# A change to a kernel

A Trainium2 kernel in raw Bass. Each change is traced through the code before it is run; then its result is given, and at the end why.

## The inputs

From the reference program:

~~~python
D_MODEL = 1024
BATCH = 1
SEQ = 256
DEPTH = 1
MLA_HEADS = 8
MLA_Q_RANK = 384
MLA_KV_RANK = 256
MLA_NOPE = 64
MLA_ROPE = 32
MLA_V = 64
MLA_SCALE = 1.0 / math.sqrt(MLA_NOPE + MLA_ROPE)
ROPE_THETA = 10000.0
FOX_HEADS = 8
FOX_DIM = 64
FOX_SCALE = 1.0 / math.sqrt(FOX_DIM)
D_FF = 2816
CONV_WIDTH = 3
BLOCK_Q = 128
EPS = 1e-6
N_ADA = 6
IN_SPLITS = (
    MLA_Q_RANK,
    MLA_KV_RANK,
    MLA_ROPE,
    FOX_HEADS * FOX_DIM,
    FOX_HEADS * FOX_DIM,
    FOX_HEADS * FOX_DIM,
    FOX_HEADS,
    D_MODEL,
    D_MODEL,
)
D_IN = sum(IN_SPLITS)
IN_OFFSETS = tuple(int(v) for v in np.cumsum(IN_SPLITS)[:-1])
DEPTH_2 = 2
N_MIXERS = 2
DIFF_HEADS = 8
DIFF_HEAD_DIM = D_MODEL // DIFF_HEADS // 2
MOBA_HEADS = 16
MOBA_HEAD_DIM = D_MODEL // MOBA_HEADS
MOBA_BLOCK = 256
MOBA_TOPK = 3
D_FF_2 = 4 * D_MODEL
Q_BLOCK = 128
MOBA_Q_CHUNK = 32
RMS_EPS = 1e-6
NEG_INF = -1e30
N_DIFF_LAYERS = (DEPTH_2 + N_MIXERS - 1) // N_MIXERS
_drawn_inputs = setup_inputs
def setup_inputs(seed=0):
    out = dict(first_inputs(seed))
    for name, value in second_inputs(seed + 1).items():
        if name != "x":
            out[name + "_2"] = value
    return out
def setup_inputs(seed=0):
    import zlib
    import numpy as np
    out = dict(_drawn_inputs(seed))
    spreads = {}
    factors = {'b_ada': 3.546,
     'norm_mix_g': 2.904,
     'q_norm_g': 8.0,
     'kv_norm_g': 3.516,
     'conv_b': 8.0,
     'diff_subln_2': 3.583,
     'mlp_norm_2': 2.708,
     'final_norm_2': 2.737}
    for name, (base, spread) in spreads.items():
        noise = np.random.default_rng([zlib.crc32(name.encode()), seed]).standard_normal(out[name].shape)
        drawn = base * np.exp(spread * noise) if base else spread * noise
        out[name] = __import__('jax').numpy.asarray(drawn.astype(out[name].dtype))
    for name, factor in factors.items():
        out[name] = (out[name] * factor).astype(out[name].dtype)
    return out
~~~

## The kernel

This version passes the check below. Parts that the changes do not touch are left out, as marked.

~~~python
import math
from contextlib import ExitStack
import numpy as np
import concourse.bass as bass
from concourse import mybir
from concourse.alu_op_type import AluOpType as ALU
F32 = mybir.dt.float32
F32R = mybir.dt.float32r
I32 = mybir.dt.int32
ACT = mybir.ActivationFunctionType
T = 256
D = 1024
CH = 2048
EPS = 1e-6
NEG = -1e30
BIG = 3e38
MLA_SCALE = 1.0 / math.sqrt(96.0)
SCALE64 = 0.125
LAM_INIT = 0.8 - 0.6 * math.exp(0.0)
TWO_PI = 2.0 * math.pi
MAGIC = 12582912.0
C1 = 6.28125
C2 = float(np.float32(np.round((TWO_PI - C1) * 2.0**18) / 2.0**18))
C3 = float(np.float32(TWO_PI - C1 - C2))
RAW = 4
HL = 3
COLS = {}
def _columns():
    at = 0
    for name, n in [
        ("c", 8), ("b_ada", 48), ("norm_mix_g", 8), ("norm_ffn_g", 8), ("norm_final_g", 8),
        ("q_norm_g", 3), ("kv_norm_g", 2), ("conv_w", 132), ("conv_b", 44), ("attn_norm", 16),
        ("mlp_norm", 16), ("final_norm", 8), ("subln", 1), ("b_forget", 1), ("invf", 1), ("sgn", 1),
        ("eps", 1), ("m1", 8), ("m2", 8), ("m3", 1), ("m4", 1), ("pick", 1),
    ]:
        COLS[name] = at
        at += n
    return at
NCOL = _columns()
QKV_ORDER = (0, 4, 1, 5, 8, 2, 6, 9, 3, 7, 10, 11)
# ... lines 41 to 59 left out
USED = {"uq": 1536}
def stream_order():
    order = weight_order()
    items = [("w", n) + order[n] for n in range(2)]
    late = [("ada", cb, kk) for cb in range(2, 6) for kk in range(4)]
    after = [3, 5, 7, 10, 13, 14, 15, 16, 17, 18, 19, 21] + [n for n in range(len(order)) if order[n][0] == "down"][1:5]
    for n in range(2, len(order)):
        items.append(("w", n) + order[n])
        if n in after:
            items.append(late.pop(0))
    return items
ORDER = weight_order()
ITEMS = stream_order()
NUMBER = {key: n for n, key in enumerate(ORDER)}
ITEM_OF = {it[1]: i for i, it in enumerate(ITEMS) if it[0] == "w"}
MORE_FROM = NUMBER[("out", 0)]
def place(n):
    if n < MORE_FROM:
        return n % HL
    return (HL, *((MORE_FROM - HL + i) % HL for i in range(HL)))[(n - MORE_FROM) % (HL + 1)]
def chunk_before(n):
    return n - HL - (n > MORE_FROM)
PARTS = [(k, t) for k in range(2) for t in range(8)]
LAST_PARTS = [(k, 2 * c + t) for k, c in ((0, 0), (0, 1), (0, 2), (1, 0), (1, 1), (1, 2), (0, 3), (1, 3)) for t in range(2)]
FIRST = NUMBER[("first", 3)]
def stages():
    out = []
    emit = lambda *s: out.append(s)
    st = {"next": 0, "have": -1, "done": -1, "banks": [0, 1, 2, 3], "at": 0}
    late_sums, chores, post = [], [], []
    def load(i):
        emit("load", i)
    def ensure(n):
        while st["next"] < len(ITEMS) and st["have"] < n:
            i = st["next"]
            it = ITEMS[i]
            if it[0] == "ada":
                cb, kk = it[1], it[2]
                if kk == 0:
                    while late_sums:
                        ada_sum(late_sums.pop(0)[1])
                emit("ada", i, cb, kk)
                if kk == 3:
                    late_sums.append((st["done"] + 2, cb))
            else:
                emit("weights", i, it[1], (0, 1))
                st["have"] = it[1]
            taken(i)
    def taken(i):
        st["next"] = i + 1
        if i + RAW < len(ITEMS):
            load(i + RAW)
    def ada_sum(cb):
        emit("ada_sum", cb, bank())
    def bank():
        b = st["banks"][st["at"] % len(st["banks"])]
        st["at"] += 1
        return b
    def refill(n):
        if late_sums and late_sums[0][0] <= n:
            ada_sum(late_sums.pop(0)[1])
        ensure(n + HL + (n + HL + 1 >= MORE_FROM))
        if chores:
            chores.pop(0)()
    heads = {"all": [], "scored": 0, "scaled": 0, "turned": 0, "valued": 0, "projected": 0}
    def middle():
        hs = heads["all"]
        scaled, turned, scored = heads["scaled"], heads["turned"], heads["scored"]
        if heads["valued"] < turned and heads["ready"](heads["valued"]):
            emit("values", hs[heads["valued"]])
            if hs[heads["valued"]][0] == "diff" and hs[heads["valued"]][1] % 2 == 1:
                g = hs[heads["valued"]][1] // 2
                post.extend([("sub_squares", g), ("sub_sums", g), ("sub_rows", g), ("sub_out", g)])
            heads["valued"] += 1
        if post:
            emit(*post.pop(0))
        if turned < scaled and turned - heads["valued"] < 2:
            emit("turn", hs[turned])
# ... lines 138 to 141 left out
    def after():
        if post:
            emit(*post.pop(0))
        if heads["scaled"] < heads["scored"]:
            emit("scale", heads["all"][heads["scaled"]])
            heads["scaled"] += 1
    def advance():
        middle()
        after()
    def flush():
        while heads["valued"] < len(heads["all"]) or post:
            advance()
    def rows(key, src, pairs=1, mid=True, fill=True, evac=None, between=None):
        n = NUMBER[key]
        ensure(n)
        for pr in range(pairs):
            b = bank()
            emit("rows", n, src, b, pr, 0)
            if pr == 0 and mid:
# ... lines 161 to 164 left out
            if pr == pairs - 1:
                st["done"] = n
            evac(n, b, pr)
        after()
        if fill:
            refill(n)
    def tokens(key, src, evac):
        n = NUMBER[key]
        ensure(n)
        b = bank()
        emit("tokens", n, src, b, 0)
        middle()
        emit("tokens", n, src, b, 1)
        st["done"] = n
        evac(n, b)
        after()
        refill(n)
    def together(keys, src, evac, before=None):
# ... lines 183 to 185 left out
        bs = [bank() for _ in keys]
# ... lines 187 to 206 left out
    def total(name, b=None):
        b = bank() if b is None else b
        emit("total", name, b)
        return b
# ... lines 211 to 222 left out
    def weigh(s):
        emit("weights", s, s, (0, 1))
        st["have"] = s
        taken(s)
    def tiles(s):
        for i in (2 * s, 2 * s + 1):
            emit("mix_tile", i)
            emit("mix_split", i)
# ... lines 231 to 261 left out
    emit("kv_squares")
    st["at"] = 0
    chores += [
        lambda: emit("forget_in"), lambda: (emit("forget_log"), emit("turn_key")), lambda: emit("forget_sum"),
# ... lines 266 to 268 left out
    refill(2)
    heads["ready"] = lambda i: NUMBER[("ukv", 0)] <= st["done"]
    latent = {}
    def latent_sums():
        for name in ("q", "kv"):
            latent[name] = total(name)
        ensure(6)
    def latent_rows():
        for name in ("q", "kv"):
            emit("spread", name, latent[name])
            emit("copy_rms", name, latent[name])
        emit("apply_q")
        emit("apply_kv")
# ... lines 282 to 284 left out
    def ev_uq_rope(n, b, pr):
        emit("ev_uq_rope", n, b, pr)
        if pr == 1:
            chores.append(lambda: emit("copy_rope"))
# ... lines 289 to 296 left out
    for pr in range(2):
        b = bank()
        emit("rows", n, "kv", b, pr, 0)
        emit("rows", n, "kv", b, pr, 1)
        emit("ev_heads", n, b, pr, "KM", 4 * pr)
    for half in range(2):
        b = bank()
        emit("ukv_values", n, b, half)
        emit("ev_vm", n, b, half)
    st["done"] = n
    after()
    refill(n)
    st["banks"] = [0, 1, 2]
    heads["all"] += [("fox", 2), ("fox", 3)] + [("mla", i) for i in range(4)]
    for g in range(8):
        rows(("in", 9 + g), "mix", evac=lambda n, b, pr, g=g: emit("ev_gate", n, b, g))
    while ("values", ("fox", 3)) not in out:
        advance()
    for i in range(4):
        n = NUMBER[("o", i)]
        ensure(n)
        emit("gates", i)
        bs = []
        for part in (1, 0):
            if i == 0 and part == 0:
                flush()
                st["banks"] = [0, 1, 2, 3]
            b = bank()
            bs.append(b)
            for nt in range(2):
                if i == 0 and part == 1:
                    advance()
                emit("o_rows", n, i, b, part, nt)
        st["done"] = n
        emit("gated", n, i, *bs)
        refill(n)
    emit("lambda")
    def ev_out(n, b, i):
        emit("ev_out", n, b, i)
        emit("square", "ffn", i)
    together([("out", 0), ("out", 1)], "y", ev_out)
    rows(("out", 2), "y", fill=False, evac=lambda n, b, pr: ev_out(n, b, 2))
    emit("ffn_gain")
    def ev_ffn_norm(n, b, pr):
        ev_out(n, b, 3)
        b = total("ffn")
        emit("spread", "ffn", b)
        emit("apply_ffn", b)
    rows(("out", 3), "y", evac=ev_ffn_norm)
    pending = []
    def ev_up(n, b, j):
        emit("ev_up", n, b, j)
        while pending:
            emit("up_gate", pending.pop(0))
    for i in range(11):
        if i == 0:
            pending.append(0)
            def ev_first(n, b, c):
                emit("ev_up", n, b, c)
                if c == 1:
                    while pending:
                        emit("up_gate", pending.pop(0))
            together([("up", 0), ("up", 1)], "ffn", ev_first)
            pending.append(1)
        else:
            rows(("up", 2 * i), "ffn", evac=lambda n, b, pr, j=2 * i: ev_up(n, b, j))
            pending.append(2 * i)
            def ev_second(n, b, pr, j=2 * i + 1):
                ev_up(n, b, j)
                if j == 21:
                    emit("up_gate", 21)
# ... lines 368 to 372 left out
            emit("down", n, "down", i - 1, 11)
            st["done"] = n
            refill(n)
    n = NUMBER[("down", 10)]
    ensure(n)
    emit("down", n, "down", 10, 11)
    st["done"] = n
    for i in range(4):
        emit("ev_down", i)
# ... lines 382 to 384 left out
    for layer in range(2):
# ... lines 386 to 388 left out
        heads.update(all=[], scored=0, scaled=0, turned=0, valued=0)
# ... lines 390 to 392 left out
        def norm_on_the_way(k):
            if k == 6:
                total(a, 3)
                refill(NUMBER[(f"qkv{layer}", 0)] - 1)
            elif k == 8:
                emit("spread", a, 3)
                emit("copy_rms", a, 3)
# ... lines 400 to 415 left out
                def ev_v(n, b, c=c):
                    emit("ev_v", n, b, layer, c - 8)
                    have_v.append(c - 8)
                tokens(key, a, ev_v)
        def have_tile(k):
            if kind == "diff":
                return ("sub_out", k // 2) in out
            return ("values", ("moba", k)) in out
        def tiles_arrive(k):
            if k == 8:
                return
            if k:
                advance()
            while not have_tile(k):
                advance()
        def ev_add(n, b, i):
            emit("ev_add", n, b, f"out{layer}", i)
            emit("gain", m, i)
            emit("square", m, i)
# ... lines 435 to 438 left out
        st.update(banks=[0, 1, 2, 3], at=3)
        rows((f"out{layer}", 3), f"o{layer}", fill=False, evac=lambda n, b, pr: ev_add(n, b, 3))
        def second_on_the_way(k):
            if k == 5:
                st["mb"] = total(m)
                refill(NUMBER[(f"out{layer}", 3)])
            elif k == 8:
                emit("spread", m, st["mb"])
                emit("copy_rms", m, st["mb"])
        pending = []
        def ev_ff1(n, b, i, last=False):
            emit("ev_ff1", n, b, layer, i)
            while pending:
                emit("ff1_square", layer, pending.pop(0))
            if last:
                emit("ff1_square", layer, i)
        pending.append(0)
        def ev_first_two(n, b, c):
            if c == 0:
                emit("ev_ff1", n, b, layer, 0)
            else:
                ev_ff1(n, b, 1)
        together([(f"ff1{layer}", 0), (f"ff1{layer}", 1)], m, ev_first_two, second_on_the_way)
        pending.append(1)
        for i in range(2, 16):
# ... lines 464 to 468 left out
            emit("down", n, f"ff2{layer}", i - 2, 16)
            st["done"] = n
            refill(n)
        for i in (14, 15):
            n = NUMBER[(f"ff2{layer}", i)]
            ensure(n)
            emit("down", n, f"ff2{layer}", i, 16)
            st["done"] = n
            if i == 14:
                refill(n)
# ... lines 479 to 494 left out
class Marks:
    def __init__(self, nc, ctx):
        self.nc, self.ctx = nc, ctx
        self.sems, self.at, self.count = {}, {}, {}
    def up(self, name, key, by=1):
        if name not in self.sems:
            self.sems[name] = self.ctx.enter_context(self.nc.semaphore(name))
        self.count[name] = self.count.get(name, 0) + by
        self.at[name, key] = self.count[name]
        return self.sems[name], by
class On:
    def __init__(self, engine, marks):
        self.engine, self.marks, self.seen = engine, marks, {}
    def wait_ge(self, name, key):
        value = self.marks.at.get((name, key), 0)
        if value > self.seen.get(name, 0):
            self.seen[name] = value
            self.engine.wait_ge(self.marks.sems[name], value)
class Count:
    def then_inc(self, sem, by):
        return self
    def wait_ge(self, sem, value):
        return self
    def same(self, *args, **kwargs):
        return self
    matmul = transpose = activation = tensor_tensor = tensor_scalar = scalar_tensor_tensor = same
    tensor_tensor_reduce = tensor_tensor_scan = tensor_copy = reciprocal = memset = dma_start = same
def build(nc, wall, wada, smalls, pos, xt, masks, lam4, alibi8, alibi16, out):
    ctx = ExitStack()
    with ctx:
        _build(nc, ctx, wall, wada, smalls, pos, xt, masks, lam4, alibi8, alibi16, out)
def _build(nc, ctx, wall, wada, smalls, pos, xt, masks, lam4, alibi8, alibi16, out):
    def sb(name, shape, dt=F32):
        return ctx.enter_context(nc.sbuf_tensor(name, shape, dt))
    raw = [sb(f"raw{i}", [128, CH]) for i in range(RAW)]
    whi = [sb(f"whi{i}", [128, CH], F32R) for i in range(HL)]
    wlo = [sb(f"wlo{i}", [128, CH], F32R) for i in range(HL)]
    X = sb("X", [128, 8, T])
    Hh = sb("Hh", [128, 8, T], F32R)
    Hl = sb("Hl", [128, 8, T], F32R)
    Oh = sb("Oh", [128, 8, T], F32R)
    Ol = sb("Ol", [128, 8, T], F32R)
    QM = sb("QM", [128, 8, T])
    KM = sb("KM", [128, 8, T])
    with ExitStack() as first:
        QF, KF = (first.enter_context(nc.sbuf_tensor(name, [128, 8, T], F32)) for name in ("QF", "KF"))
    whi.append(sb("whi3", [128, CH], F32R))
    wlo.append(sb("wlo3", [128, CH], F32R))
    V = sb("V", [128, 2, 1024])
    GA = sb("GA", [128, 16, T])
    ACC = sb("ACC", [128, 1024])
    SQ = sb("SQ", [128, 4, T])
    COS = sb("COS", [128, T])
    SIN = sb("SIN", [128, T])
    PB = sb("PB", [128, 4, 384])
    PT = sb("PT", [128, 4, 384])
    TT = sb("TT", [128, 2, T])
    RB = sb("RB", [128, 2, T])
    ID = sb("ID", [128, 128])
    TRI = sb("TRI", [128, T])
    ONES = sb("ONES", [128, 128])
    SM = sb("SM", [128, NCOL])
    ADA = sb("ADA", [128, 48])
    GS = sb("GS", [128, 16])
    CA = sb("CA", [128, 8])
    GC = sb("GC", [128, 8])
    ST = sb("ST", [128, 10])
    RS = sb("RS", [128, 8])
    NM = sb("NM", [128, 8])
    LM = sb("LM", [128, 6])
    SW = sb("SW", [128, 1])
    LV = sb("LV", [128, 256])
    PS = ctx.enter_context(nc.psum_tensor("PS", [128, 8, 512], F32))
    def col(name, i=0, n=1, p0=0, p1=128):
        return SM[p0:p1, COLS[name] + i:COLS[name] + i + n]
    def whole(x):
        return x[:, :, :].rearrange("p a b -> p (a b)")
    def pair(x, a):
        return x[:, a:a + 2, :].rearrange("p j t -> p (j t)")
    def two(b):
        return PS[:, b, :].rearrange("p (j t) -> p j t", j=2)
    def f32(ap):
        return ap.bitcast(F32)
    PBf, PTf = whole(PB), whole(PT)
    posi = TT[:, 0, :].bitcast(I32)
    ANG = PTf[:, 0:256]
    FK = V[:, 0, 0:256]
    VF, VM = V[:, :, 512:1024], V[:, :, 0:512]
    first_ada = [raw[2][:, :], raw[3][:, :]] + [whole(x) for x in (KM, QF, KF, V, GA[:, 0:8], GA[:, 8:16])]
    sum2, sq2 = PBf[:, 512:1024], PTf[:, 1024:1536]
    TILES = {"QF": QF, "KF": KF, "QM": QM, "KM": KM}
    OB = 3
    def latent(k):
        return PBf[:, k * T:(k + 1) * T]
    RMS = {"x": (0, 0), "q": (2, 1), "kv": (0, 0), "ffn": (0, None), "a1": (0, 0), "m0": (2, 0), "m1": (2, 0), "end": (0, None)}
    DIM = {"q": 384, "kv": 256}
    FOLDED = ("a0", "a1", "m0", "m1")
    def rms(name):
        at = RMS[name][0]
        return ST[:, at:at + 2]
    def gain(name, k):
        if name == "a0":
            return GC[:, k:k + 1]
        if name == "a1":
            return col("attn_norm", 8 + k)
        return col("mlp_norm", 8 * int(name[1]) + k)
    def taken(name):
        return NUMBER[{"a0": ("up", 21), "a1": ("ff10", 15), "m0": ("qkv0", 11), "m1": ("qkv1", 11)}[name]]
    def slots(head):
        s = 2 * (head[1] % 2)
        return s, s + 1
    def bias(head, j):
        if head[0] in ("fox", "mla"):
            return TRI[:, :]
        return GA[:, head[1], :] if head[0] == "diff" else GA[:, 2 * head[1] + j, :]
    def score_scale(head):
        return MLA_SCALE if head[0] == "mla" else SCALE64
    def out_tile(head):
        return 4 + head[1] if head[0] == "fox" else head[1]
    def split_key(src, k):
        return {"kv": ("lat", 3 + k), "y": ("y", k // 2), "o0": ("o0", k // 2)}.get(src, (src, k))
    def hidden_key(kind, i, k):
        return (kind, 2 * i + k) if kind == "down" else (kind, i)
    def hidden_free(kind, i):
        if i >= 4:
            return NUMBER[(kind, i - 4)]
        return NUMBER[("o", 3)] if kind == "down" else NUMBER[("out" + kind[3], 3)]
    def heads_free(head):
        return NUMBER[{"fox": ("ukv", 0), "mla": ("ukv", 0), "diff": ("down", 10), "moba": ("ff20", 15)}[head[0]]]
    def half_cols(n, half):
        return slice(half * CH // 2, min(USED.get(ORDER[n][0], CH), (half + 1) * CH // 2))
    STEPS = stages()
    marks = Marks(nc, ctx)
    up = marks.up
    def sync(e):
        on = On(e, marks)
        e.dma_start(SM[:, :], smalls).then_inc(*up("d_small", 0, 16))
        e.dma_start(X[:, :, :], xt).then_inc(*up("d_x", 0, 16))
        def load(i):
            slot, it = i % RAW, ITEMS[i]
            if i in (2, 3):
                on.wait_ge("t_arow", 0)
            elif i >= RAW:
                was = ITEMS[i - RAW]
                if was[0] == "w":
                    on.wait_ge("v_wlo", (was[1], 1))
                else:
                    on.wait_ge("v_ada", ("late", was[1], 2 * was[2] + 1))
            if it[0] == "ada":
                e.dma_start(raw[slot][:, :], wada[it[1] * 4 + it[2]]).then_inc(*up(f"d_raw{slot}", i, 16))
            else:
                n = USED.get(it[2], CH)
                e.dma_start(raw[slot][:, 0:n], wall[it[1]][:, 0:n]).then_inc(*up(f"d_raw{slot}", i, 16))
# ... lines 648 to 667 left out
    def gpsimd(e):
        e.memset(ONES[:, :], 1.0).then_inc(*up("g_ones", 0))
    def tensor(e):
        on = On(e, marks)
        free = {}
        def bank(b):
            if b in free:
                on.wait_ge(*free[b])
        def weights_there(n, last):
            on.wait_ge("a_whi", (n, (last - 1) // (CH // 2)))
            on.wait_ge("v_wlo", (n, (last - 1) // (CH // 2)))
        def split_there(key):
            on.wait_ge("a_xhi", key)
            on.wait_ge("v_xlo", key)
        def three(dst, wh, wl, a, b, start, stop, share=False):
            e.matmul(dst, wh, a, start=start, stop=False, skip_group_check=share)
            e.matmul(dst, wh, b, start=False, stop=False, skip_group_check=share)
            return e.matmul(dst, wl, a, start=False, stop=stop, skip_group_check=share)
        def sums(b, c0, tiles, name):
            for i, tile in enumerate(tiles):
                if callable(tile):
                    tile = tile()
                for half in range(2):
                    m = e.matmul(
                        PS[:, b, c0 + half:c0 + half + 1], tile[:, half * 128:half * 128 + 128], ONES[:, 0:1],
                        start=i == 0 and half == 0, stop=i == len(tiles) - 1, skip_group_check=True)
            m.then_inc(*up("t_sq", name))
        def spread(b, c0, src, n):
            for h in range(n):
                m = e.transpose(
                    PS[:, b, c0 + 128 * h:c0 + 128 * h + 128], src[:, h:h + 1].to_broadcast([128, 128]), ID[:, :])
            return m
        def features(n, src):
            hi, lo = (Oh, Ol) if src in ("lat", "kv", "o0", "o1") else (Hh, Hl)
            if src == "lat":
                return hi, lo, 3, 512, 0
            if src == "kv":
                return hi, lo, 2, 1024, 3
            return hi, lo, 8, 256, 0
        for step, *a in STEPS:
# ... lines 708 to 715 left out
                    def second_pair():
                        on.wait_ge("v_sq", ("x", 1))
                        return SQ[:, 2, :]
# ... lines 719 to 733 left out
                    def last_squares():
                        on.wait_ge("a_sq", (name, 3))
                        return SQ[:, 0, :]
                    on.wait_ge("v_sq", (name, 2))
                    sums(b, 0, [SQ[:, 2, :], SQ[:, 3, :], last_squares, SQ[:, 1, :]], name)
            elif step == "spread":
                name, b = a
                on.wait_ge("d_id", 0)
                if name == "a0":
                    on.wait_ge("v_r", "both")
# ... lines 744 to 748 left out
            elif step == "copy_rms":
                free[a[1]] = ("a_rb", a[0])
            elif step == "ada_rows":
                p, half = a
                on.wait_ge("a_c", 0)
                if half == 0:
                    bank(4 + p % 2)
                on.wait_ge(f"d_ada{2 * p + half}", 0)
                for q in range(4):
                    m = e.matmul(
                        PS[32 * q:32 * q + 32, 4 + p % 2, :],
                        CA[:, 4 * half + q:4 * half + q + 1].to_broadcast([128, 32]),
                        first_ada[2 * p + half][:, q * 512:q * 512 + 512], start=half == 0, stop=half == 1)
                if half == 1:
                    m.then_inc(*up("t_arow", p))
                    free[4 + p % 2] = ("a_arow", p)
            elif step == "ada_columns":
                p, = a
                on.wait_ge("a_arow", p)
                on.wait_ge("d_small", 0)
                bank(6 + p % 2)
                for q in range(4):
                    at = (p % 2) * 512 + q * 128
                    m = e.matmul(PS[:, 6 + p % 2, q:q + 1], PBf[:, at:at + 128], col("pick"), start=True, stop=True)
                m.then_inc(*up("t_ada", ("first", p)))
                free[6 + p % 2] = ("v_adab", ("first", p))
            elif step == "ada_sum":
                cb, b = a
                on.wait_ge("v_ada", ("late", cb, 7))
                bank(b)
                for j in range(8):
                    m = e.matmul(
                        PS[:, b, j:j + 1], ACC[:, j * 128:(j + 1) * 128], ONES[:, 0:1], start=True, stop=True)
                m.then_inc(*up("t_ada", ("late", cb)))
                free[b] = ("v_adab", ("late", cb))
            elif step == "slice":
                s, parts = a
                for k, t in parts:
                    at, key = k * 1024 + t * 128, ("mix", 2 * s + k)
                    weights_there(s, at + 128)
                    split_there(key)
                    m = three(
                        PS[:, t // 2, (t % 2) * T:(t % 2) * T + T], whi[place(s)][:, at:at + 128],
                        wlo[place(s)][:, at:at + 128], Hh[:, 2 * s + k, :], Hl[:, 2 * s + k, :],
                        s == 0 and k == 0 and t % 2 == 0, s == 3 and k == 1, True)
                    if k == 1 and t % 2 == 1 and (s == 3 or t == 7):
                        m.then_inc(*up("t_mm", (s, t // 2)))
                        marks.at["t_mm", s] = marks.at["t_mm", (s, t // 2)]
            elif step == "part":
                n, src, b, k = a
                hi, lo, _, _, _ = features(n, src)
                key, slot = split_key(src, k), place(n)
                for nt in range(2):
                    at = k * 256 + nt * 128
                    wh, wl = whi[slot][:, at:at + 128], wlo[slot][:, at:at + 128]
                    dst = PS[:, b, nt * T:nt * T + T]
                    bank(b)
                    weights_there(n, at + 128)
                    on.wait_ge("a_xhi", key)
                    e.matmul(dst, wh, hi[:, k, :], start=k == 0 and nt == 0, stop=False, skip_group_check=True)
                    e.matmul(dst, wl, hi[:, k, :], start=False, stop=False, skip_group_check=True)
                    on.wait_ge("v_xlo", key)
                    m = e.matmul(dst, wh, lo[:, k, :], start=False, stop=k == 7, skip_group_check=True)
                if k == 7:
                    m.then_inc(*up("t_mm", (n, 0)))
                    marks.at["t_mm", n] = marks.at["t_mm", (n, 0)]
            elif step == "rows":
# ... lines 816 to 818 left out
                if nt == 0:
                    bank(b)
                for k in range(kts):
                    at = k * ncols + (2 * pr + nt) * 128
# ... lines 823 to 830 left out
            elif step == "tokens":
                n, src, b, half = a
                slot = place(n)
                if half == 0:
                    bank(b)
                for k in range(8):
                    weights_there(n, k * 256 + 256)
# ... lines 838 to 923 left out
            elif step == "scores":
                head, = a
                kind, i = head
                for j, slot in enumerate(slots(head)):
# ... lines 928 to 947 left out
                    e.matmul(PS[:, b, 0:128], q[:, 0:128], k[:, 0:128], start=True, stop=True)
                    e.matmul(PS[:, b, 128:384], q[:, 128:256], k[:, 0:256], start=True, stop=True).then_inc(
                        *up("t_s", (head, slot)))
                    free[b] = ("v_s", (head, slot))
            elif step == "turn":
                head, = a
                on.wait_ge("d_id", 0)
                for slot in slots(head)[:1 if head[0] == "diff" else 2]:
                    b = 6 + slot % 2
# ... lines 957 to 962 left out
            elif step == "values":
                head, = a
                kind, i = head
                for j, slot in enumerate(slots(head)[:1 if kind == "diff" else 2]):
# ... lines 967 to 981 left out
                    e.matmul(dst[:, 0:256], v[:, 0, :], PT[:, slot, 0:256], start=True, stop=False)
                    e.matmul(dst[:, 128:256], v[:, 1, :], PT[:, slot, 256:384], start=False, stop=True).then_inc(
                        *up("t_o", (head, slot)))
                if kind == "diff":
# ... lines 986 to 1001 left out
    def scalar(e):
        on = On(e, marks)
        x_at = {k: ("d_x", 0) for k in range(8)}
        sq_free, rb_free, tt_free, pt_free = {}, {}, {}, {}
        def is_free(held, *at):
            for i in at:
                if i in held:
                    on.wait_ge(*held[i])
        e.dma_start(posi, pos).then_inc(*up("d_pos", 0, 16))
        e.dma_start(ID[:, :], masks[:, 0:128]).then_inc(*up("d_id", 0, 16))
        e.dma_start(TRI[:, :], masks[:, 128:384]).then_inc(*up("d_tri", 0, 16))
        e.dma_start(LV[:, :], lam4).then_inc(*up("d_lam", 0, 16))
        for step, *a in STEPS:
# ... lines 1015 to 1024 left out
            elif step == "silu_c":
                on.wait_ge("d_small", 0)
                e.activation(CA[:, :], col("c", 0, 8), ACT.Silu).then_inc(*up("a_c", 0))
                e.activation(ST[:, 8:9], col("eps"), ACT.Sqrt)
            elif step == "root_table":
# ... lines 1030 to 1055 left out
            elif step == "total":
                name, b = a
                if name == "a0":
                    on.wait_ge("t_sq", "both")
                    e.activation(ST[:, 4:6], PS[:, b, 0:2], ACT.Sqrt, bias=col("eps"), scale=1.0 / D).then_inc(
                        *up("a_sqrt", name))
                    on.wait_ge("v_r", "second")
                    e.activation(ST[:, 0:2], ST[:, 0:2], ACT.Sqrt, bias=col("eps")).then_inc(*up("a_sqrt", "both"))
                else:
                    on.wait_ge("t_sq", name)
                    e.activation(
                        rms(name), PS[:, b, 0:2], ACT.Sqrt, bias=col("eps"), scale=1.0 / DIM.get(name, D)).then_inc(
                        *up("a_sqrt", name))
                sq_free.update({i: ("t_sq", name) for i in range(4)})
# ... lines 1070 to 1081 left out
            elif step == "mix_tile":
# ... lines 1083 to 1085 left out
                is_free(tt_free, i % 2)
                e.activation(TT[:, i % 2, :], QM[:, i, :], ACT.Identity, scale=GS[:, i:i + 1], bias=ADA[:, i:i + 1]).then_inc(
                    *up("a_x", i))
            elif step == "mix_split":
# ... lines 1090 to 1112 left out
            elif step == "apply_ffn":
                on.wait_ge("t_mm", NUMBER[("out", 3)])
                for k in range(8):
                    on.wait_ge("v_nrm", ("ffn", k))
                    e.activation(Hh[:, k, :], TT[:, k % 2, :], ACT.Identity, bias=ADA[:, 24 + k:25 + k]).then_inc(
                        *up("a_xhi", ("ffn", k)))
                rb_free[0] = ("v_nrm", ("ffn", 7))
# ... lines 1120 to 1126 left out
            elif step == "final_squares":
# ... lines 1128 to 1134 left out
                for j in range(2):
                    on.wait_ge(*x_at[2 * i + j])
                    e.activation(
                        (sq2 if i else sum2)[:, j * T:j * T + T], X[:, 2 * i + j, :], ACT.Square,
                        scale=col("norm_final_g", 2 * i + j)).then_inc(*up("a_sq", ("final", i, j)))
            elif step == "ev_cq":
                n, b = a
# ... lines 1142 to 1239 left out
            elif step == "sub_sums":
                g, = a
                on.wait_ge("t_sq", ("sub", g))
                e.activation(ST[:, 6:10], PS[:, 7, 0:4], ACT.Sqrt, bias=col("eps"), scale=1.0 / 128).then_inc(
                    *up("a_sqrt", ("sub", g)))
            elif step == "sub_out":
# ... lines 1246 to 1314 left out
            elif step == "final_gains":
                for k in (2 * a[0], 2 * a[0] + 1):
                    on.wait_ge(*x_at[k])
                    e.activation(QM[:, k, :], X[:, k, :], ACT.Copy, scale=col("final_norm", k)).then_inc(
                        *up("a_x", ("end", k)))
            elif step == "finish":
# ... lines 1321 to 1323 left out
    def vector(e):
        on = On(e, marks)
        x_at = {k: ("d_x", 0) for k in range(8)}
        tt_free, pb_free = {}, {}
        def is_free(held, *at):
            for i in at:
                if i in held:
                    on.wait_ge(*held[i])
        def low(dst, src, hi, key):
            on.wait_ge("a_xhi", key)
            e.tensor_tensor(dst, src, f32(hi), ALU.subtract).then_inc(*up("v_xlo", key))
        def root_over(dst, name):
            on.wait_ge("a_sqrt", name)
            e.reciprocal(dst, dst).then_inc(*up("v_rec", name))
        def trig_there():
            on.wait_ge("a_sin", 0)
            on.wait_ge("v_rope", "signs")
        for step, *a in STEPS:
# ... lines 1342 to 1350 left out
                    e.tensor_tensor(
                        wlo[place(n)][:, c], raw[i % RAW][:, c], f32(whi[place(n)][:, c]), ALU.subtract).then_inc(
                        *up("v_wlo", (n, half)))
            elif step == "ada_columns":
                p, = a
                on.wait_ge("t_ada", ("first", p))
                on.wait_ge("d_small", 0)
                for at, c in ((2 * p, 0), (8 + 2 * p, 2)):
                    m = e.tensor_tensor(
                        ADA[:, at:at + 2], PS[:, 6 + p % 2, c:c + 2], col("b_ada", at, 2), ALU.add)
                m.then_inc(*up("v_adab", ("first", p)))
                on.wait_ge("v_adab", ("first", p))
                e.scalar_tensor_tensor(
                    GS[:, 2 * p:2 * p + 2], ADA[:, 8 + 2 * p:10 + 2 * p], 1.0, col("norm_mix_g", 2 * p, 2),
                    ALU.add, ALU.mult).then_inc(*up("v_gs", p))
            elif step == "ada":
                i, cb, kk = a
                for half in range(2):
                    k = 2 * kk + half
                    src = raw[i % RAW][:, half * 1024:(half + 1) * 1024]
                    on.wait_ge(f"d_raw{i % RAW}", i)
                    if k == 0:
                        on.wait_ge("a_c", 0)
                        if cb > 2:
                            on.wait_ge("t_ada", ("late", cb - 1))
                        e.tensor_scalar(ACC[:, :], src, CA[:, 0:1], None, ALU.mult).then_inc(*up("v_ada", ("late", cb, k)))
                    else:
                        on.wait_ge("v_ada", ("late", cb, k - 1))
                        e.scalar_tensor_tensor(ACC[:, :], src, CA[:, k:k + 1], ACC[:, :], ALU.mult, ALU.add).then_inc(
                            *up("v_ada", ("late", cb, k)))
            elif step == "ada_sum":
                cb, b = a
                on.wait_ge("t_ada", ("late", cb))
                on.wait_ge("d_small", 0)
                e.tensor_tensor(ADA[:, cb * 8:(cb + 1) * 8], PS[:, b, 0:8], col("b_ada", cb * 8, 8), ALU.add).then_inc(
                    *up("v_adab", ("late", cb)))
            elif step == "positions":
                on.wait_ge("d_pos", 0)
                e.tensor_copy(ANG, posi).then_inc(*up("v_rope", "positions"))
            elif step == "angles":
                on.wait_ge("v_rope", "positions")
                on.wait_ge("d_small", 0)
                e.tensor_scalar(ANG, ANG, col("invf"), None, ALU.mult).then_inc(*up("v_rope", "angles"))
                on.wait_ge("v_rope", "angles")
                ks, rs = PTf[:, 256:512], PTf[:, 512:768]
                kc, rc = PTf[:, 768:1024], PTf[:, 1024:1280]
                e.tensor_scalar(kc, ANG, 1.0 / TWO_PI, 0.25, ALU.mult, ALU.add).then_inc(*up("v_rope", "c0"))
                e.tensor_scalar(ks, ANG, 1.0 / TWO_PI, MAGIC, ALU.mult, ALU.add).then_inc(*up("v_rope", "s0"))
                on.wait_ge("v_rope", "c0")
                e.tensor_scalar(kc, kc, MAGIC, None, ALU.add).then_inc(*up("v_rope", "c1"))
                on.wait_ge("v_rope", "s0")
                e.tensor_scalar(ks, ks, MAGIC, None, ALU.subtract).then_inc(*up("v_rope", "s1"))
                on.wait_ge("v_rope", "c1")
                e.tensor_scalar(kc, kc, MAGIC, None, ALU.subtract).then_inc(*up("v_rope", "c2"))
                on.wait_ge("v_rope", "s1")
                e.scalar_tensor_tensor(rs, ks, -C1, ANG, ALU.mult, ALU.add).then_inc(*up("v_rope", "s2"))
                on.wait_ge("v_rope", "c2")
                e.scalar_tensor_tensor(rc, kc, -C1, ANG, ALU.mult, ALU.add).then_inc(*up("v_rope", "c3"))
                on.wait_ge("v_rope", "s2")
                e.scalar_tensor_tensor(rs, ks, -C2, rs, ALU.mult, ALU.add).then_inc(*up("v_rope", "s3"))
# ... lines 1411 to 1422 left out
            elif step == "signs":
                on.wait_ge("a_sin", 1)
                e.tensor_scalar(SIN[:, :], SIN[:, :], col("sgn"), None, ALU.mult).then_inc(*up("v_rope", "signs"))
            elif step == "final_gain":
                on.wait_ge("d_small", 0)
                e.tensor_tensor(GC[:, :], col("norm_final_g", 0, 8), col("attn_norm", 0, 8), ALU.mult)
            elif step == "x_squares":
                on.wait_ge("d_x", 0)
# ... lines 1431 to 1483 left out
            elif step == "ffn_gain":
                on.wait_ge("v_adab", ("late", 4))
                e.scalar_tensor_tensor(
                    GS[:, 8:16], ADA[:, 32:40], 1.0, col("norm_ffn_g", 0, 8), ALU.add, ALU.mult).then_inc(
                    *up("v_gs", "ffn"))
            elif step == "apply_ffn":
                b, = a
                on.wait_ge("t_row", "ffn")
                on.wait_ge("v_gs", "ffn")
                on.wait_ge("v_adab", ("late", 3))
                on.wait_ge("t_mm", NUMBER[("out", 3)])
                for k in range(9):
# ... lines 1496 to 1523 left out
            elif step == "residual":
                k, = a
                on.wait_ge("a_rb", "a0")
                e.scalar_tensor_tensor(
                    X[:, k, :], X[:, k, :], col("norm_final_g", k), RB[:, 1, :], ALU.mult, ALU.mult).then_inc(
                    *up("v_x", ("res", k)))
                x_at[k] = ("v_x", ("res", k))
            elif step == "forget_in":
# ... lines 1532 to 1534 left out
                trig_there()
                e.tensor_scalar(z, FK[0:16, :], col("b_forget", 0, 1, 0, 16), None, ALU.add).then_inc(*up("v_f", "z"))
                on.wait_ge("v_f", "z")
                e.scalar_tensor_tensor(az, z, -1.0, z, ALU.mult, ALU.max).then_inc(*up("v_f", "in"))
            elif step == "forget_sum":
# ... lines 1540 to 1545 left out
                on.wait_ge("v_f", "sum")
                e.tensor_scalar(rf, fc, col("m3", 0, 1, 0, 16), col("m4", 0, 1, 0, 16), ALU.mult, ALU.add).then_inc(
                    *up("v_f", "keys"))
            elif step == "turn_key":
# ... lines 1550 to 1574 left out
                e.tensor_tensor(gf, PS[:, b0, :], gf, ALU.mult).then_inc(*up("v_y", (i, 0)))
                on.wait_ge("t_mm", (n, 0))
                e.tensor_tensor(gm, PS[:, b1, :], gm, ALU.mult).then_inc(*up("v_y", (i, 1)))
                on.wait_ge("v_y", (i, 1))
                e.tensor_tensor(gm, gm, gf, ALU.add).then_inc(*up("v_y", (i, 2)))
                low(pair(Hl, 2 * i), gm, pair(Hh, 2 * i), ("y", i))
            elif step == "lambda":
# ... lines 1582 to 1588 left out
                e.scalar_tensor_tensor(LM[:, 4:5], LM[:, 2:3], LAM_INIT, LM[:, 3:4], ALU.add, ALU.subtract).then_inc(
                    *up("v_lam", "lambda"))
                e.tensor_scalar(SW[:, :], col("subln"), 1.0 - LAM_INIT, None, ALU.mult).then_inc(*up("v_lam", "gain"))
            elif step == "scores":
                head, = a
# ... lines 1594 to 1661 left out
            elif step in ("ev_out", "ev_down"):
                if step == "ev_out":
                    n, b, i = a
                    on.wait_ge("t_mm", (n, 0))
                    on.wait_ge("v_adab", ("late", 2))
                    gate, name = 16, "out"
                else:
                    i, = a
                    n, b = NUMBER[("down", 10)], 4 + i
                    on.wait_ge("t_mm", (n, i))
                    on.wait_ge("v_adab", ("late", 5))
                    gate, name = 40, "down"
                for j in range(2):
# ... lines 1675 to 1744 left out
def _tiles(w, cols):
    k = w.shape[0] // 128
    return w[:, cols].reshape(k, 128, len(cols)).transpose(1, 0, 2).reshape(128, k * len(cols))
def _chunks(a):
# ... lines 1749 to 1752 left out
    cols_in = np.concatenate([cq, np.tile(ff, 8), kr, kr[sw], ckv, fk, fq, fv, gm, gf])
# ... lines 1754 to 1756 left out
    up = np.concatenate([np.concatenate([r(128) + 128 * j, 2816 + r(128) + 128 * j]) for j in range(22)])
# ... lines 1758 to 1782 left out
def _slopes(n):
    return np.array([2.0 ** (-8.0 * (h + 1) / n) for h in range(n)], dtype=np.float32)
def _alibi(n):
    dist = (128 + np.arange(128)[:, None] - np.arange(256)[None, :]).astype(np.float32)
    t = -_slopes(n)[None, :, None] * dist[:, None, :] / np.float32(SCALE64)
    return np.where(dist[:, None, :] >= 0, t, np.float32(NEG)).astype(np.float32)
def _smalls(a):
    def tiles(v):
        return np.asarray(v).reshape(-1, 128).T
# ... lines 1792 to 1796 left out
    parts = [
# ... lines 1798 to 1800 left out
        np.tile(a["b_forget"][0], 16)[:, None], inv[p % 16][:, None].astype(np.float32),
# ... lines 1802 to 1806 left out
def _layout(a):
# ... lines 1808 to 1813 left out
    return {
# ... lines 1815 to 1817 left out
        "pos": np.tile(a["positions"], (128, 1)),
        "xt": a["x"][0].T.reshape(8, 128, 256).transpose(1, 0, 2),
        "masks": masks.astype(np.float32),
        "lam4": np.tile(a["diff_lambda_2"][0].reshape(1, 256), (128, 1)),
# ... lines 1822 to 1824 left out
def kernel(**inputs):
    import concourse.bacc as _bacc
    from concourse.bass_utils import run_bass_kernel_spmd as _run
    a = {k: np.asarray(v) for k, v in inputs.items()}
    arrays = {k: np.ascontiguousarray(v) for k, v in _layout(a).items()}
    nc = _bacc.Bacc("TRN2", target_bir_lowering=False, num_devices=1)
    aps = [nc.dram_tensor(k, v.shape, mybir.dt.from_np(v.dtype), kind="ExternalInput").ap() for k, v in arrays.items()]
    o = nc.dram_tensor("out", (128, 8, 256), F32, kind="ExternalOutput").ap()
    build(nc, *aps, o)
    r = _run(nc, [arrays], core_ids=[0])
    y = r.results[0]["out"]
    return np.ascontiguousarray(y.transpose(1, 0, 2).reshape(1024, 256).T).reshape(1, 256, 1024)
~~~

## The check

Each version is built for the chip and then run in the instruction-level simulator with its race detector on. The run must end, and the outputs must be finite and agree with the reference within bounds. A version can fail by a data race, a semaphore race, a deadlock, NaN or inf, wrong values, a read of memory that it has not written, or a refusal by the build. The simulator fills memory that was never written with NaN and refuses most reads of bytes that still belong to an earlier tile.

## Change 1, to the kernel above

~~~diff
--- before.py
+++ after.py
@@ -110,7 +110,8 @@
         if i + RAW < len(ITEMS):
             load(i + RAW)
     def ada_sum(cb):
-        emit("ada_sum", cb, bank())
+        for half in range(2):
+            emit("ada_sum", cb, half, bank())
     def bank():
         b = st["banks"][st["at"] % len(st["banks"])]
         st["at"] += 1
@@ -517,7 +518,7 @@
         return self
     def same(self, *args, **kwargs):
         return self
-    matmul = transpose = activation = tensor_tensor = tensor_scalar = scalar_tensor_tensor = same
+    matmul = transpose = tensor_reduce = activation = tensor_tensor = tensor_scalar = scalar_tensor_tensor = same
     tensor_tensor_reduce = tensor_tensor_scan = tensor_copy = reciprocal = memset = dma_start = same
 def build(nc, wall, wada, smalls, pos, xt, masks, lam4, alibi8, alibi16, out):
     ctx = ExitStack()
@@ -773,14 +774,15 @@
                 m.then_inc(*up("t_ada", ("first", p)))
                 free[6 + p % 2] = ("v_adab", ("first", p))
             elif step == "ada_sum":
-                cb, b = a
+                cb, half, b = a
                 on.wait_ge("v_ada", ("late", cb, 7))
+                on.wait_ge("d_id", 0)
                 bank(b)
-                for j in range(8):
-                    m = e.matmul(
-                        PS[:, b, j:j + 1], ACC[:, j * 128:(j + 1) * 128], ONES[:, 0:1], start=True, stop=True)
-                m.then_inc(*up("t_ada", ("late", cb)))
-                free[b] = ("v_adab", ("late", cb))
+                for j in range(4):
+                    at = (4 * half + j) * 128
+                    m = e.transpose(PS[:, b, j * 128:j * 128 + 128], ACC[:, at:at + 128], ID[:, :])
+                m.then_inc(*up("t_ada", ("late", cb, half)))
+                free[b] = ("v_asum", (cb, half))
             elif step == "slice":
                 s, parts = a
                 for k, t in parts:
@@ -1372,18 +1374,24 @@
                     if k == 0:
                         on.wait_ge("a_c", 0)
                         if cb > 2:
-                            on.wait_ge("t_ada", ("late", cb - 1))
+                            on.wait_ge("t_ada", ("late", cb - 1, 1))
                         e.tensor_scalar(ACC[:, :], src, CA[:, 0:1], None, ALU.mult).then_inc(*up("v_ada", ("late", cb, k)))
                     else:
                         on.wait_ge("v_ada", ("late", cb, k - 1))
                         e.scalar_tensor_tensor(ACC[:, :], src, CA[:, k:k + 1], ACC[:, :], ALU.mult, ALU.add).then_inc(
                             *up("v_ada", ("late", cb, k)))
             elif step == "ada_sum":
-                cb, b = a
-                on.wait_ge("t_ada", ("late", cb))
+                cb, half, b = a
+                on.wait_ge("t_ada", ("late", cb, half))
+                at = cb * 8 + 4 * half
+                e.tensor_reduce(
+                    ADA[:, at:at + 4], PS[:, b, :].rearrange("p (j t) -> p j t", j=4), mybir.AxisListType.X, ALU.add).then_inc(
+                    *up("v_asum", (cb, half)))
                 on.wait_ge("d_small", 0)
-                e.tensor_tensor(ADA[:, cb * 8:(cb + 1) * 8], PS[:, b, 0:8], col("b_ada", cb * 8, 8), ALU.add).then_inc(
-                    *up("v_adab", ("late", cb)))
+                on.wait_ge("v_asum", (cb, half))
+                m = e.tensor_tensor(ADA[:, at:at + 4], ADA[:, at:at + 4], col("b_ada", at, 4), ALU.add)
+                if half == 1:
+                    m.then_inc(*up("v_adab", ("late", cb)))
             elif step == "positions":
                 on.wait_ge("d_pos", 0)
                 e.tensor_copy(ANG, posi).then_inc(*up("v_rope", "positions"))
~~~

### Trace

1. The diff, hunk by hunk.
- `ada_sum(cb)` emits two steps and calls `bank()` twice per cb instead of once.
- `Count` gains `tensor_reduce`.
- Tensor `ada_sum`: eight ones-matmuls become four transposes per half, of `ACC` through `ID`, filling 512 columns of bank b. `t_ada` keys become `("late", cb, half)`, and `free[b]` becomes `("v_asum", (cb, half))`.
- Vector `ada`: the wait before `ACC` is rewritten names `("late", cb - 1, 1)`.
- Vector `ada_sum`: a reduce writes `ADA[:, at:at + 4]`, an in-place bias add follows, and `v_adab` is raised only at half 1.

2. Is the arithmetic the same? The transpose puts `ACC[t, at + p]` at `PS[p, j*128 + t]`. The reduce over the innermost axis, length 128, gives the sum over t for partition p. The old matmul with `ONES[:, 0:1]` gave the same sum. Half 0 covers tiles 0..3 and half 1 tiles 4..7; for cb=2 they land in ADA columns 16..19 and 20..23. The values agree.

3. Are the operands legal? Four times 128 fp32 is 2048 bytes, one bank. `ACC`, `ID` and PSUM are fp32. Vector reads one PSUM tensor. `ID` is loaded by the scalar queue, and `on.wait_ge("d_id", 0)` stands before the transposes. The positional order of `tensor_reduce` is not printed, so nothing is claimed from it.

4. Is `ACC` kept until both halves are read? The first write of cb=3 waits on `("late", cb - 1, 1)`, raised by the last transpose of half 1. The Trainium skill, on the tensor engine, says MATMULs complete in program order, so half 0 is also done. This closes. A reader of the old key `("late", cb)` in an omitted line would get 0 from `marks.at.get` and not wait; no printed line is such a reader.

5. Does the Vector chain hold? The reduce raises `v_asum`, `on.wait_ge("v_asum", (cb, half))` follows, then the add reads and writes ADA. The half 0 add has no increment; the half 1 add raises `v_adab` later on the same engine, whose queue is FIFO. In between stand the half 1 reduce and a wait on its completion. The bank is released by `v_asum`, after its only PSUM reader. This closes.

6. What does the second `bank()` call do to the rotation? `st["banks"][st["at"] % len(st["banks"])]` is safe only while simultaneously live banks differ. `rows` and `tokens` call `evac` before `refill`, so a sum issued in `refill` meets no open group of theirs. The delicate place is the `o` loop: at i=0, part 1 takes a bank from `[0, 1, 2]`, then `flush()` runs, `st["banks"] = [0, 1, 2, 3]` is set, and part 0 takes the next one. With A as the count at entry, the banks are A % 3 and (A+1) % 4. They coincide when A mod 12 is 3, 4 or 5.

7. What is A? `st["at"] = 0` comes at `kv_squares`. `weight_order` is left out, but sizes fix much of it. Input columns: 384+64+64+256+1536+2048 = 4352, that is 17 chunks of 256. Four make up `first`, and `("in", 9 + g)` takes eight, which leaves in 4..8: three row chunks (fk's rest, fq) and two token chunks (fv). `USED` 1536 = 3*512 gives uq two chunks of two pairs; `ukv` prints four `bank()` calls; the latent totals take two; the gates take eight. Without ada sums: 3+2+4+4+2+8 = 23.

8. How many ada sums fall before o0? Numbers: first 0..3, eight chunks 4..11, gates 12..19, o 20..23, out 24. The ada items of cb=2 follow w3, w5, w7, w10. The last is taken in `refill(8)`, threshold 10, and summed in `refill(10)`. Those of cb=3 follow w13..w16; the last is taken in `refill(14)`, and the cb=4 kk=0 item after w17 flushes the sum in `refill(15)`. The cb=4 kk=3 item after w21 is taken in `refill(19)`, threshold 21, so its sum comes in `refill(21)`, after o0. Two sums lie before.

9. Before the change: A = 23+2 = 25, banks 25 % 3 = 1 and 26 % 4 = 2, distinct, which fits the passing kernel. After: A = 23+4 = 27, banks 27 % 3 = 0 and 28 % 4 = 0. Both products of o0 are given bank 0. Nothing printed in `flush`, `advance` or `after` calls `bank()`.

10. Does a wait save the shared bank? `gated` on Vector reads `PS[:, b0, :]`, and only then `on.wait_ge("t_mm", (n, 0))` and `PS[:, b1, :]`. It therefore expects part 0 possibly still running while b0 is read. The tensor side's part 0 calls for its bank through `free`. Where the release of an o bank is registered is left out. If it is entered at the `gated` step, as `copy_rms` does for its bank, it comes after both parts in program order, and part 0 writes bank 0 with no order against Vector's read. If it is entered inside `o_rows` with `("v_y", (i, 0))`, part 0 would wait for the read and the collision would be harmless. `gated` being emitted only after both parts favours the former.

11. What follows in the former case? TensorE writes bank 0 for part 0 while Vector's read of part 1 waits at most on part 1's matmuls. The Trainium skill's PSUM page says two engines on the same bank and quadrant at once collide, with wrong reads. The values would also be wrong, since part 1's sum is overwritten, but the unordered pair is met first.

12. Other rotations: later o tiles take consecutive counts modulo 4, and their pairs differ. At i=1 the cb=4 sum takes two banks after `gated` is emitted, and they are protected if `free` is set there. cb=5's sum falls in the up/down loop, whose banks release per evacuation; part of that loop is left out.

13. Weighing: the transposes, reduce and waits close. The extra two `bank()` calls before o0 move its pair from banks 1 and 2 to bank 0 twice. The forecast is a data race between o0's second product and Vector's read of the first; wrong values would be the same fault seen later. The open point is the hidden `free` entry, with the count reconstructed from sizes.

Verdict before the run: it fails with a data race (chance of passing: 27 in 100).

### Result

The version failed with a data race.

~~~text
PsumBankConflict: PSUM bank conflict (core 0): DVE READ(PS) and the earlier PE WRITE(PS) both use PSUM bank 0, partitions 0-31, and nothing orders them: the earlier instruction is PE instruction #1204 and engine DVE is only synchronized with PE instructions through #1180.
Prior Instruction I-5555 :  PE Matmult out=[dt.float32@PS_set+256:[[4096, 128], [1, 256]]] in=[dt.float32r@Oh_set+768:[[2048, 128], [1, 256]], dt.float32r@wlo2_set+896:[[2048, 128], [1, 128]]] start_tensor_calc=False stop_tensor_calc=True tile_size=(128, 128) tile_position=(0, 0)  update:S[t_mm]++1
Current Instruction I-2464 : DVE TensorTensor wait:S[a_sg]>=1 out=[dt.float32@GA_set+2048:[[4096, 128], [1, 512]]] in=[dt.float32@PS_set:[[4096, 128], [1, 512]], dt.float32@GA_set+2048:[[4096, 128], [1, 512]]] op=AluOpType.mult  update:S[v_y]++1
~~~

## Trying a fix

Steps 9 and 10 found this: PE's Matmult into PS+256 is o0's part 0, DVE's TensorTensor reads part 1, both in bank 0. The second `bank()` per sum caused it. One bank for both halves, guarded by `v_asum`, restores every later rotation, not only o0's.

~~~diff
--- before.py
+++ after.py
@@ -111,6 +111,7 @@
             load(i + RAW)
     def ada_sum(cb):
+        b = bank()
         for half in range(2):
-            emit("ada_sum", cb, half, bank())
+            emit("ada_sum", cb, half, b)
     def bank():
         b = st["banks"][st["at"] % len(st["banks"])]
~~~

Each sum again advances the rotation once, so o0 gets banks 1 and 2, as in the passing kernel. Half 1's transposes wait, through `free[b]`, for half 0's reduce, the only reader of that bank; the reduce needs only half 0's transposes, so no cycle arises. The sums of cb=2 and cb=3 precede the reported fault, so `tensor_reduce` was already reached there. What remains is a hidden reader of the unsignalled half 0 add, or a value mismatch. Chance of passing: 88 in 100.

The patched version passed the check.

The run confirms that one bank per sum removes the reported conflict; the patched version was not run on a chip. The patch cures the pair in this program and keeps the transposes and the reduce. It gives up a second bank, so half 1's transposes wait for half 0's reduce. The `o` loop, where `st["banks"]` grows while `st["at"]` runs on, still relies on its count and could be mended too. That the rotation equals the passing kernel's follows from the diffs, since each sum again calls `bank()` once; that o0 gets banks 1 and 2 rests on the recount, and so partly on left-out lines.

## Why change 1 failed

Two consecutive `bank()` calls are not sure to give different banks when the list changes length between them while `st["at"]` runs on. In the `o` loop both products of o0 are needed at once, and the list changes length between their calls. Before the change only the count protected them: `25 % 3 = 1` and `26 % 4 = 2`, a recount that rests partly on left-out lines.

A chip would be harmed (not run): part 0 can overwrite part 1's sum before Vector has read it. The Trainium skill's PSUM page also makes a PE write at the same time as a Vector read of one bank and quadrant a hardware error, mostly with wrong data.

The trace in hindsight. The forecast was right. Steps 6 to 9 decided it: the lists of three and four banks coincide when the count modulo 12 is 3, 4 or 5, and the recounted 27 gives 3. Steps 7 and 8 rested on the left-out `weight_order` and on sizes. Step 10 left open whether a hidden `free` entry orders part 0 behind the read; the message settles it, since #1204 is unordered with the DVE read. Step 3's doubt about the operand order of `tensor_reduce` is eased by the patched version, which keeps the call and passes.

To carry over. When a change adds or removes a call to a shared bank counter, recompute the banks wherever the list changes length while an earlier bank is still live. Here a list of three followed by a list of four can return the same bank on consecutive calls.
